# A change to a kernel

A Trainium2 kernel in Tile. Each change is traced through the code before it is run; then its result is given, and at the end why.

## The inputs

From the reference program:

~~~python
D_MODEL = 1024
BATCH = 1
SEQ = 1024
DEPTH = 1
SSD_EXPAND = 2
D_INNER = SSD_EXPAND * D_MODEL
SSD_HEAD_DIM = 64
SSD_HEADS = D_INNER // SSD_HEAD_DIM
SSD_GROUPS = 4
SSD_HEADS_PER_GROUP = SSD_HEADS // SSD_GROUPS
SSD_STATE = 128
SSD_CONV = 4
SSD_CHUNK = 128
SSD_CONV_DIM = D_INNER + 2 * SSD_GROUPS * SSD_STATE
MLA_HEADS = 16
MLA_Q_LORA = 256
MLA_KV_LORA = 128
MLA_NOPE = 64
MLA_ROPE = 32
MLA_QK_DIM = MLA_NOPE + MLA_ROPE
MLA_V_DIM = 64
MLA_WIDTH = MLA_HEADS * MLA_V_DIM
ROPE_THETA = 10000.0
ATTN_Q_BLOCK = 128
D_FF = 2816
FFN_CONV = 3
NORM_EPS = 1e-6
OFF_Z = D_INNER
OFF_XBC = OFF_Z + SSD_CONV_DIM
OFF_DT = OFF_XBC + SSD_HEADS
OFF_QA = OFF_DT + MLA_Q_LORA
OFF_KVA = OFF_QA + MLA_KV_LORA
OFF_KR = OFF_KVA + MLA_ROPE
IN_COLS = OFF_KR + 2 * D_MODEL
kernel_name = "hybrid_ssd_mla_gated_convffn"
~~~

The reference program's inputs, by name, type and shape:

~~~text
x: float32 [1, 1024, 1024]
norm_mix_g: float32 [1, 1024]
w_in: float32 [1, 1024, 7616]
conv_ssd_w: float32 [1, 4, 3072]
conv_ssd_b: float32 [1, 3072]
dt_bias: float32 [1, 32]
a_log: float32 [1, 32]
d_skip: float32 [1, 32]
ssd_norm_g: float32 [1, 2048]
w_ssd_proj: float32 [1, 2048, 1024]
q_a_norm_g: float32 [1, 256]
w_uq: float32 [1, 256, 1536]
kv_a_norm_g: float32 [1, 128]
w_ukv: float32 [1, 128, 2048]
q_norm_g: float32 [1, 96]
k_norm_g: float32 [1, 96]
w_mla_proj: float32 [1, 1024, 1024]
gate_b: float32 [1, 2048]
w_o: float32 [1, 1024, 1024]
norm_ffn_g: float32 [1, 1024]
w_up: float32 [1, 1024, 5632]
conv_ffn_w: float32 [1, 3, 5632]
conv_ffn_b: float32 [1, 5632]
w_down: float32 [1, 2816, 1024]
~~~

## The kernel

This version passes the check below. Parts that the changes do not touch are left out, as marked.

~~~python
from contextlib import ExitStack
import numpy as np
import concourse.bass as bass
import concourse.tile as tile
from concourse import mybir
from concourse._compat import with_exitstack
F32 = mybir.dt.float32
F32R = mybir.dt.float32r
I32 = mybir.dt.int32
AF = mybir.ActivationFunctionType
ALU = mybir.AluOpType
AX = mybir.AxisListType
PSUM = bass.MemoryType.PSUM
P = 128
T = 1024
NT = T // P
D = 1024
KD = D // P
EPS = 1e-6
NEG = -1.0e30
HEADS = 32
GROUPS = 4
MH = 16
FFT = 22
QSCALE = 96.0 ** -0.5
CG_MIX = 0
CG_CONVW = CG_MIX + 8
CG_CONVB = CG_CONVW + 24 * 4
CG_GATEB = CG_CONVB + 24
CG_SSDG = CG_GATEB + 16
CG_DSKIP = CG_SSDG + 16
CG_QA = CG_DSKIP + 16
CG_KVA = CG_QA + 2
CG_QG = CG_KVA + 1
CG_KG = CG_QG + 1
CG_FFNG = CG_KG + 1
CG_FW = CG_FFNG + 8
CG_FB = CG_FW + 44 * 3
CG_DTB = CG_FB + 44
CG_ALOG = CG_DTB + 32
CG_QR = CG_ALOG + 32
CG_KR = CG_QR + 32
NCOL = CG_KR + 32
CC_ID = 0
CC_TRI = CC_ID + 128
CC_ONE = CC_TRI + 128
NCON = CC_ONE + 128
PACE = (
# ... lines 49 to 58 left out
WARM = 16
@with_exitstack
def tile_hybrid_layer(ctx: ExitStack, tc: tile.TileContext, x, cols, cons, w_main, w_small, w_uq, w_ukv,
                      w_ssd, w_mla, w_o, w_up, w_down, out, pace=PACE):
    nc = tc.nc
    V, S, G, PE = nc.vector, nc.scalar, nc.gpsimd, nc.tensor
    const = ctx.enter_context(tc.tile_pool(name="const", bufs=1))
    dram = ctx.enter_context(tc.tile_pool(name="dram", bufs=1, space=bass.MemoryType.DRAM))
    wpool = ctx.enter_context(tc.tile_pool(name="wpool", bufs=2))
    lt = ctx.enter_context(tc.tile_pool(name="lt", bufs=3))
    hp = ctx.enter_context(tc.tile_pool(name="hp", bufs=16))
    pl = ctx.enter_context(tc.tile_pool(name="pl", bufs=2, space=PSUM))
    ac_d = dram.tile([HEADS, T], F32, name="ac_d")
    at_d = dram.tile([D, T], F32, name="at_d")
    l_d = dram.tile([MH, T], F32, name="l_d")
    y_d = dram.tile([2 * D, T], F32, name="y_d")
    z_d = dram.tile([2 * D, T], F32, name="z_d")
    g_d = dram.tile([2 * D, T], F32, name="g_d")
    m_d = dram.tile([D, T], F32, name="m_d")
    x2_d = dram.tile([T, D], F32, name="x2_d")
    cl = const.tile([P, NCOL], F32, name="cl")
    cn = const.tile([P, NCON], F32, name="cn")
# ... lines 81 to 83 left out
    hgb = const.tile([P, 16], F32, name="hgb")
    hds = const.tile([P, 16], F32, name="hds")
    qg = const.tile([P, 1], F32, name="qg")
    dtt = const.tile([P, NT, HEADS], F32, name="dtt")
    dte = const.tile([P, NT, HEADS], F32, name="dte")
    acum = const.tile([P, NT, HEADS], F32, name="acum")
    cdec = const.tile([P, NT, HEADS], F32, name="cdec")
    def col(c):
        return cl[:, c:c + 1]
    def hs_(half):
        return slice(half * 512, half * 512 + 512)
    def rsqrt_mean(dst, ss, n):
        w = dst.shape[1]
        v = const.tile([P, 32], F32, name="rsv", bufs=1)[:, 0:w]
        a = const.tile([P, 32], F32, name="rsa", bufs=1)[:, 0:w]
        V.tensor_scalar(v, ss, 1.0 / n, EPS, op0=ALU.mult, op1=ALU.add)
        V.tensor_scalar(dst.bitcast(I32), v.bitcast(I32), 1, None, op0=ALU.logical_shift_right)
        V.tensor_scalar(dst.bitcast(I32), dst.bitcast(I32), -1.0, float(0x5F3759DF), op0=ALU.mult, op1=ALU.add)
        for _ in range(3):
            V.scalar_tensor_tensor(a, dst, -0.5, v, op0=ALU.mult, op1=ALU.mult)
            V.tensor_tensor(a, a, dst, op=ALU.mult)
            V.scalar_tensor_tensor(dst, a, 1.5, dst, op0=ALU.add, op1=ALU.mult)
    def split(raw, hi, lo, eng=None):
        S.copy(hi, raw)
        (eng or V).tensor_sub(lo, raw, hi.bitcast(F32))
    w_eng = [G]
    def load_split(src, n, hi, lo):
        raw = wpool.tile([P, 512], F32, name="wraw", bufs=2)[:, 0:n]
        nc.sync.dma_start(out=raw, in_=src)
        split(raw, hi, lo, w_eng[0])
    def load_w(src, shape):
        hi = wpool.tile(shape, F32R, name="whi")
        lo = wpool.tile(shape, F32R, name="wlo")
        n = shape[1] // 2
        for j in range(2):
            s = slice(j * n, (j + 1) * n)
            flat = "p a b -> p (a b)"
            load_split(src[:, s, :].rearrange(flat), 512, hi[:, s, :].rearrange(flat), lo[:, s, :].rearrange(flat))
        return hi, lo
    def mm3(ps, a, b, first, last, **more):
        (ah, al), (bh, bl) = a, b
        PE.matmul(ps, lhsT=ah, rhs=bh, start=first, stop=False, **more)
        PE.matmul(ps, lhsT=ah, rhs=bl, start=False, stop=False, **more)
        PE.matmul(ps, lhsT=al, rhs=bh, start=False, stop=last, **more)
    def act_tile():
        return hp.tile([P, 2, 512], F32R, name="h")
    def load_act(src, r0, s):
        raw = lt.tile([P, 512], F32, name="lt")
        nc.sync.dma_start(out=raw, in_=src[r0:r0 + P, s])
        t = act_tile()
        split(raw, t[:, 0, :], t[:, 1, :])
        return t
    def steps(ws, acts, ps, ks, n):
        for k in ks:
            hi, lo = ws[k // KD]
            mm3(ps, (hi[:, k % KD, :], lo[:, k % KD, :]), (acts[k][:, 0, :], acts[k][:, 1, :]), k == 0, k == n - 1)
            yield True
    def lin_tile():
        return pl.tile([P, 512], F32, name="lin")
    def drain(gens):
        for g in gens:
            for _ in g:
                pass
    background = []
    places = [0]
    def advance(n):
        while n > 0 and background:
            r = next(background[0], None)
            if r is None:
                background.pop(0)
            elif not r:
                return
            else:
                n -= 1
    def fill():
        i = places[0]
        places[0] += 1
        advance(int(pace[i], 36) if i < len(pace) else 0)
    def flush(left=0):
        while len(background) > left:
            for _ in background[0]:
                assert _
            background.pop(0)
    def norm(tiles, outs, pool, ss=None, junk=None, group=1, alternate=None):
        for i0 in range(0, 4, group):
            st = pool.tile([P, 4, group], F32, name="nst")
# ... lines 170 to 194 left out
    def transposed(tiles, k, gcol, psp, name="tps"):
        ps = psp.tile([P, 512], F32, name=name)
        for i in range(4):
            PE.transpose(ps[:, i * P:(i + 1) * P], tiles[i][:, k * P:(k + 1) * P], ident)
        t = act_tile()
        S.activation(t[:, 0, :], ps, AF.Copy, scale=col(gcol + k))
        V.scalar_tensor_tensor(t[:, 1, :], ps, col(gcol + k), t[:, 0, :].bitcast(F32),
                               op0=ALU.mult, op1=ALU.subtract)
        return t
    mctx = ctx.enter_context(ExitStack())
    mp = mctx.enter_context(tc.tile_pool(name="mp", bufs=1))
    qah = mp.tile([P, 2, T], F32R, name="qah")
    qal = mp.tile([P, 2, T], F32R, name="qal")
    kvh = mp.tile([P, T], F32R, name="kvh")
    kvl = mp.tile([P, T], F32R, name="kvl")
    krr = mp.tile([P, NT, 32], F32, name="krr")
    krs = mp.tile([P, NT], F32, name="krs")
    rq = mp.tile([P, 4, NT, 16], F32, name="rq")
    h = [[], []]
    at = []
    def load_at(k, s, pool, name):
        raw = pool.tile([P, 512], F32, name=name, bufs=3)
        nc.sync.dma_start(out=raw, in_=at_d[k * P:(k + 1) * P, s])
        t = act_tile()
        split(raw, t[:, 0, :], t[:, 1, :])
        return t
    gate0 = []
    def gate_tile(ct):
        w = gate0[0] if ct == 0 else load_w(w_main[40 + ct], [P, KD, P])
        for half in range(2):
            while len(h[half]) < KD:
                yield False
            ps = lin_tile()
            yield from steps([w], h[half], ps, range(KD), KD)
            gt = lt.tile([P, 512], F32, name="lt")
            S.activation(gt, ps, AF.Tanh, bias=hgb[:, ct:ct + 1], scale=0.5)
            nc.sync.dma_start(out=g_d[ct * P:(ct + 1) * P, hs_(half)], in_=gt)
    pend = []
    def later():
        while pend:
            pend.pop(0)()
    def z_tiles(*cts):
        ws = [load_w(w_main[ct], [P, KD, P]) for ct in cts]
        for half in range(2):
            for w, ct in zip(ws, cts):
                ps = lin_tile()
                for k, _ in enumerate(steps([w], h[half], ps, range(KD), KD)):
                    if half and cts[-1] == 15 and k % 2 == 0:
                        at.append(load_at(len(at), hs_(0), dp, "rb"))
                    yield True
                zt = lt.tile([P, 512], F32, name="lt")
                S.activation(zt, ps, AF.Tanh, scale=0.5)
                V.scalar_tensor_tensor(zt, zt, 1.0, ps, op0=ALU.add, op1=ALU.mult)
                later()
                nc.sync.dma_start(out=z_d[ct * P:(ct + 1) * P, hs_(half)], in_=zt)
    background += [gate_tile(c) for c in range(16)] + [z_tiles(c) for c in range(11)]
    bctx = ExitStack()
    bp = bctx.enter_context(tc.tile_pool(name="bp", bufs=1))
    bps = bctx.enter_context(tc.tile_pool(name="bps", bufs=2, space=PSUM))
    with tc.tile_pool(name="ap", bufs=2) as apool, tc.tile_pool(name="bls", bufs=4, space=PSUM) as bls:
        sm = bp.tile([P, NT, 448], F32, name="sm")
        sq = sm.rearrange("p a b -> p (a b)")
        sq = [sq[:, 1536:2560], sq[:, 2560:3584]]
        xs = [apool.tile([P, D], F32, name="xt", bufs=8) for _ in range(NT)]
        ws = [(bp.tile([P, 2, 448], F32R, name="shi", bufs=4), bp.tile([P, 2, 448], F32R, name="slo", bufs=4))
# ... lines 260 to 265 left out
        def small_load(k):
            raws.append(apool.tile([P, 448], F32, name="wsraw", bufs=3) if k % 5 > 1 else
                        wpool.tile([P, 512], F32, name="wraw", bufs=2)[:, 0:448])
            nc.sync.dma_start(out=raws[k], in_=w_small[:, k, :])
# ... lines 270 to 274 left out
        def small_split(k):
            hi, lo = ws[k // 2]
            S.copy(hi[:, k % 2, :], raws[k])
            G.tensor_sub(lo[:, k % 2, :], raws[k], hi[:, k % 2, :].bitcast(F32))
            if k + 5 < KD:
                small_load(k + 5)
        ss = bp.tile([P, 2, NT], F32, name="lss")
        def small(half, k, banks):
            hi, lo = ws[k // 2]
            for i in range(4):
                tk = slice(i * P, (i + 1) * P)
                mm3(banks[i][:, :448], (h[half][k][:, 0, tk], h[half][k][:, 1, tk]), (hi[:, k % 2, :], lo[:, k % 2, :]),
                    k == 0, k == KD - 1)
        for _ in range(WARM):
            PE.transpose(bps.tile([P, 512], F32, name="tps")[:, 0:P], ident, ident)
        n0, n1 = [norm(xs[i:i + 4], xs[i:i + 4], apool, junk=sq, group=4) for i in (0, 4)]
        for _ in range(4):
# ... lines 292 to 294 left out
        for half in range(2):
            tiles = xs[4 * half:4 * half + 4]
            banks = [bls.tile([P, 512], F32, name="bl") for _ in range(4)]
# ... lines 298 to 318 left out
            for i in range(4):
                t = 4 * half + i
                S.copy(sm[:, t, :], banks[i][:, :448])
                junk = bp.tile([P, 384], F32, name="ljunk", bufs=1)
# ... lines 323 to 329 left out
    rr = bp.tile([P, 2, NT], F32, name="lrr")
# ... lines 331 to 338 left out
    for half in range(2):
        for b in range(3):
            fill()
            ps = bps.tile([P, 512], F32, name="tps")
# ... lines 343 to 349 left out
    bq = bctx.enter_context(tc.tile_pool(name="bq", bufs=1))
    tabs = bq.tile([P, 256], F32, name="tabs")
# ... lines 352 to 354 left out
    rk = bq.tile([P, 4, NT, 16], F32, name="rk")
# ... lines 356 to 363 left out
    sq = bq.tile([P, NT, 32], F32, name="krsq")
    V.tensor_tensor(sq, kr, kr, op=ALU.mult)
    V.tensor_reduce(krs, sq, axis=AX.X, op=ALU.add)
    tmp = bq.tile([P, NT, 16], F32, name="krtmp")
# ... lines 368 to 373 left out
    v = bq.tile([P, NT, HEADS], F32, name="dv")
    e = bq.tile([P, NT, HEADS], F32, name="de")
    u = bq.tile([P, NT, HEADS], F32, name="du")
# ... lines 377 to 379 left out
    V.tensor_tensor(e, e, v, op=ALU.min)
    S.activation(e, e, AF.Exp)
    V.tensor_scalar(u, e, 2.0, None, op0=ALU.add)
    V.reciprocal(u, u)
    V.tensor_tensor(e, e, u, op=ALU.mult)
    V.tensor_tensor(u, e, e, op=ALU.mult)
# ... lines 386 to 388 left out
    V.scalar_tensor_tensor(dtt, dtt, 1.0, e, op0=ALU.add, op1=ALU.mult)
    V.tensor_scalar(v, v, 0.0, None, op0=ALU.max)
    V.scalar_tensor_tensor(dtt, dtt, 2.0, v, op0=ALU.mult, op1=ALU.add)
    ea = bq.tile([P, HEADS], F32, name="ea")
# ... lines 393 to 396 left out
    ps = bps.tile([P, 512], F32, name="tps")
    PE.matmul(ps[:, 0:256], lhsT=tri, rhs=va, start=True, stop=True)
    S.copy(acum.rearrange("p t h -> p (t h)"), ps[:, 0:256])
    ps = bps.tile([P, 512], F32, name="tps")
    PE.matmul(ps[:, 0:256], lhsT=ones, rhs=va, start=True, stop=True)
    tot = bq.tile([P, NT * HEADS], F32, name="tot")
# ... lines 403 to 406 left out
    V.tensor_scalar(dtt, dtt, 0.5, None, op0=ALU.mult)
    V.scalar_tensor_tensor(dte.rearrange("p t h -> p (t h)"), tot, 0.25, dtt.rearrange("p t h -> p (t h)"),
                           op0=ALU.mult, op1=ALU.mult)
    act_ = bq.tile([HEADS, T], F32, name="act_")
    for half in range(2):
        fill()
        ps = bps.tile([P, 512], F32, name="tps")
# ... lines 414 to 418 left out
    with tc.tile_pool(name="cp", bufs=2) as cp, tc.tile_pool(name="pss", bufs=4, space=PSUM) as pss, \
            tc.tile_pool(name="psv", bufs=2, space=PSUM) as psv:
        negw = cp.tile([P, 512], F32, name="negw", bufs=1)
        nc.sync.dma_start(out=negw, in_=cons[:, NCON + 256:NCON + 768])
        negt = cp.tile([P, P], F32, name="negt", bufs=1)
        V.tensor_scalar(negt, tri, -NEG, NEG, op0=ALU.mult, op1=ALU.add)
        nid = cp.tile([P, P], F32R, name="nid", bufs=1)
        V.tensor_scalar(nid, ident, -1.0, None, op0=ALU.mult)
        mcol = [cp.tile([P, 100], F32R, name=f"mc{hd}", bufs=1) for hd in range(2)]
# ... lines 428 to 431 left out
        def qkv_steps(pr):
            lo = cp.tile([P, 640], F32R, name="wql", bufs=1)
            hi = cp.tile([P, 640], F32R, name="wqh", bufs=1)
            load_split(w_uq[pr].rearrange("p k n -> p (k n)"), 384, hi[:, 0:384], lo[:, 0:384])
            load_split(w_ukv[pr], 256, hi[:, 384:640], lo[:, 384:640])
            vt = cp.tile([P, NT, 128], F32, name="vt")
            halves = []
            qkv[pr] = (halves, vt)
            for half in range(2):
                qk = cp.tile([P, 4, 4, 97], F32, name="qk")
# ... lines 442 to 444 left out
                ss = cp.tile([P, 4, 4], F32, name="qss")
                for t in range(4):
# ... lines 447 to 455 left out
                    if t % 2:
                        t2 = slice(t - 1, t + 1)
                        sqt = cp.tile([P, 512], F32, name="sqt", bufs=1)
# ... lines 459 to 468 left out
                rr = cp.tile([P, 4, 4], F32, name="qrr")
                rsqrt_mean(rr.rearrange("p t h -> p (t h)"), ss.rearrange("p t h -> p (t h)"), 96)
                for hd in range(2):
# ... lines 472 to 479 left out
                    ra = cp.tile([P, 4, 16], F32, name="ra")
                    rb = cp.tile([P, 4, 16], F32, name="rb")
# ... lines 482 to 488 left out
        def bank():
            return pss.tile([P, 512], F32, name="s")
        def qk_transposed(pr, half, hd, kind):
            qk = qkv[pr][0][half]
            g = (qg if kind == "q" else col(CG_KG))[0:97]
            ps = bank()
            for i in range(4):
                PE.transpose(ps[0:97, i * P:(i + 1) * P], qk[:, i, hd if kind == "q" else 2 + hd, :], ident)
            th = cp.tile([97, 512], F32R, name=f"{kind}h{half}")
            tl = cp.tile([97, 512], F32R, name=f"{kind}l{half}")
            S.activation(th, ps[0:97], AF.Copy, scale=g)
            V.scalar_tensor_tensor(tl, ps[0:97], g, th.bitcast(F32), op0=ALU.mult, op1=ALU.subtract)
            qkvT[pr, half, hd, kind] = (th, tl)
        def maxima(pr, half, hd):
            qh = qkvT[pr, half, hd, "q"][0]
            nm = cp.tile([P, 2, 4], F32, name="nm")
# ... lines 505 to 529 left out
        def key_block(pr, half, j, hd, accs):
# ... lines 531 to 539 left out
            e = cp.tile([P, 512], F32, name="e", bufs=6)
            S.activation(e[:, c0:512], ps[:, 0:w], AF.Exp)
            if j == 0:
                accs.append(cp.tile([P, 512], F32, name="acc"))
# ... lines 544 to 547 left out
        def values(pr, j, es, c0, pv, first, last):
            vt = qkv[pr][1]
            for hd in range(2):
                PE.matmul(pv[hd * 64:(hd + 1) * 64, c0:512], lhsT=vt[:, j, hd * 64:(hd + 1) * 64],
                          rhs=es[hd][:, c0:512], start=first, stop=last)
        def output(pr, half, accs, pv):
            ao = cp.tile([P, 512], F32, name="ao", bufs=1)
# ... lines 555 to 560 left out
            lr = cp.tile([P, 512], F32, name="e", bufs=6)
# ... lines 562 to 565 left out
        def chain(*gens):
            for g in gens:
                yield from g
        def transposes(pr, half):
            for kind in ("k", "q"):
                for hd in range(2):
                    qk_transposed(pr, half, hd, kind)
                    yield
        def both(pr, half):
            a, b = maxima(pr, half, 0), maxima(pr, half, 1)
            for _ in range(5):
                for g in (a, b):
                    next(g, None)
                    yield
        SIDE = [[1, 1, 1, 1, 1, 1, 1, 1, 2, 2, 2, 2], [1] * 10 + [0] * 1 + [2] * 7 + [0] * 6]
        def attention():
            for g, n in ((qkv_steps(0), 10), (transposes(0, 0), 4), (both(0, 0), 10)):
                for _ in range(n):
                    fill()
                    next(g, None)
            queue = []
            def value_step():
                pr, half, j, es, pv, accs = queue.pop(0)
                last = j == 4 * half + 3
                values(pr, j, es, max(0, j - 4 * half) * P, pv, j == 0, last)
                if last:
                    fill()
                    output(pr, half, accs, pv)
            for pr in range(npair):
                for half in range(2):
                    if half == 0:
                        side = chain(transposes(pr, 1), both(pr, 1))
                    elif pr + 1 < npair:
                        side = chain(qkv_steps(pr + 1), transposes(pr + 1, 0), both(pr + 1, 0))
                    else:
                        side = iter(())
                    todo = iter(SIDE[half])
                    def aside():
                        for _ in range(next(todo)):
                            fill()
                            next(side, None)
                    pv = psv.tile([P, 512], F32, name="pv")
                    accs = []
                    for j in range(4 * half + 4):
                        es = []
                        for hd in range(2):
                            fill()
                            es.append(key_block(pr, half, j, hd, accs))
                            aside()
                        queue.append((pr, half, j, es, pv, accs))
                        if len(queue) > 2:
                            fill()
                            value_step()
                        aside()
                    for _ in side:
                        fill()
            while queue:
                fill()
                value_step()
        attention()
        flush()
        lv = l_d.rearrange("h (c t) -> (h c) t", t=P)
        ls = cp.tile([P, 512], F32, name="e", bufs=6)[:, 0:P]
        nc.sync.dma_start(out=ls, in_=lv)
        V.reciprocal(ls, ls)
        nc.sync.dma_start(out=lv, in_=ls)
# ... lines 632 to 634 left out
    with tc.tile_pool(name="dp", bufs=2) as dp, tc.tile_pool(name="psx", bufs=1, space=PSUM) as psx, \
            tc.tile_pool(name="psy", bufs=1, space=PSUM) as psy:
        chan = {}
        finished = [0]
        abcs, zts = [], []
        def abc_load(n):
            if n < GROUPS * NT:
                g, c = divmod(n, NT)
                t = dp.tile([P, 8, P], F32, name="abc", bufs=3)
                nc.scalar.dma_start(out=t, in_=ac_d[8 * g:8 * g + 8, c * P:(c + 1) * P].partition_broadcast(P))
                abcs.append(t)
        def z_load(n):
            if n < GROUPS * NT:
                g, c = divmod(n, NT)
                t = dp.tile([P, 4, P], F32, name="zt")
                nc.scalar.dma_start(out=t, in_=z_d[4 * g * P:4 * (g + 1) * P, c * P:(c + 1) * P]
                                    .rearrange("(j p) t -> p j t", p=P))
                zts.append(t)
        def conv_tile(ct, c):
            w = load_w(w_main[16 + ct], [P, KD, P])
            raw = dp.tile([P, T + 3], F32, name="craw")
            G.memset(raw[:, 0:3], 0.0)
            cw = CG_CONVW + 4 * ct
            for half in range(2):
                ps = lin_tile()
                yield from steps([w], h[half], ps, range(KD), KD)
                S.copy(raw[:, 3 + half * 512:3 + half * 512 + 512], ps)
                later()
            S.activation(c, raw[:, 3:T + 3], AF.Identity, bias=col(CG_CONVB + ct), scale=col(cw + 3))
            for k in range(3):
                V.scalar_tensor_tensor(c, raw[:, k:k + T], col(cw + k), c, op0=ALU.mult, op1=ALU.add)
            def silu():
                th = raw[:, 0:T]
                S.activation(th, c, AF.Tanh, scale=0.5)
                V.scalar_tensor_tensor(c, th, 1.0, c, op0=ALU.add, op1=ALU.mult)
            pend.append(silu)
        def conv_group(g):
            for n in (16, 20):
                chan[n + g] = dp.tile([P, T], F32, name="chan", bufs=4)
                yield from conv_tile(n + g, chan[n + g])
            while finished[0] < g - 1:
                yield False
            chan[g] = dp.tile([P, 4, T], F32, name="xg")
            for j in range(4):
                yield from conv_tile(4 * g + j, chan[g][:, j, :])
        def ssd_inputs(g, c):
            Bt, Ct, xs = chan[16 + g], chan[20 + g], chan[g]
            cs = slice(c * P, (c + 1) * P)
            hs = slice(8 * g, 8 * g + 8)
            abc_load(g * NT + c + 1)
            abc = abcs.pop(0)
            xp = psx.tile([P, 512], F32, name="xp")
            for j in range(4):
                PE.transpose(xp[:, j * P:(j + 1) * P], xs[:, j, cs], ident)
            sp = psx.tile([P, 512], F32, name="sp")
            PE.matmul(sp[:, 0:P], lhsT=Bt[:, cs], rhs=Ct[:, cs], start=True, stop=True)
            if c < NT - 1:
                PE.transpose(sp[:, 256:384], Bt[:, cs], ident)
            sm = dp.tile([P, P], F32, name="sm_")
            V.scalar_tensor_tensor(sm, sp[:, 0:P], 0.25, tri, op0=ALU.mult, op1=ALU.mult)
            seg = dp.tile([P, 8, P], F32, name="seg")
            for hd in range(8):
                S.activation(seg[:, hd, :], abc[:, hd, :], AF.Relu, bias=acum[:, c, 8 * g + hd:8 * g + hd + 1],
                             scale=-1.0)
            S.activation(seg, seg, AF.Exp, scale=-1.0)
            V.tensor_tensor(seg, seg, sm.unsqueeze(1).broadcast_to([P, 8, P]), op=ALU.mult)
            xv = xp.rearrange("p (h d) -> p h d", d=64)
            xdt = dp.tile([P, 512], F32, name="xdt")
            V.tensor_tensor(xdt.rearrange("p (h d) -> p h d", d=64), xv,
                            dtt[:, c, hs].unsqueeze(2).broadcast_to([P, 8, 64]), op=ALU.mult)
            xde = bt = None
            if c < NT - 1:
                xde = dp.tile([P, 512], F32, name="xde")
                V.tensor_tensor(xde.rearrange("p (h d) -> p h d", d=64), xv,
                                dte[:, c, hs].unsqueeze(2).broadcast_to([P, 8, 64]), op=ALU.mult)
                bt = dp.tile([P, P], F32, name="bt")
                V.tensor_copy(bt, sp[:, 256:384])
            if c > 0:
                S.activation(abc, abc, AF.Exp)
                V.tensor_tensor(abc, abc, Ct[:, cs].unsqueeze(1).broadcast_to([P, 8, P]), op=ALU.mult)
            return abc, seg, xdt, xde, bt
        def ssd_state(g, c, inp, st):
            hs = slice(8 * g, 8 * g + 8)
            _, _, _, xde, bt = inp
            sn = psx.tile([P, 512], F32, name="sn")
            PE.matmul(sn, lhsT=bt, rhs=xde, start=True, stop=True)
            nst = dp.tile([P, 512], F32, name="st", bufs=3)
            if c == 0:
                S.copy(nst, sn)
            else:
                G.tensor_tensor(nst.rearrange("p (h d) -> p h d", d=64), st.rearrange("p (h d) -> p h d", d=64),
                                cdec[:, c, hs].unsqueeze(2).broadcast_to([P, 8, 64]), op=ALU.mult)
                V.tensor_tensor(nst, nst, sn, op=ALU.add)
            return nst
        def ssd_output(g, c, inp, st):
            abc, seg, xdt, _, _ = inp
            cs = slice(c * P, (c + 1) * P)
            yp = psy.tile([P, 512], F32, name="yp", bufs=2)
            for j in range(4):
# ... lines 734 to 737 left out
                if c > 0:
                    for e in range(2):
                        hd = 2 * j + e
                        PE.matmul(yp[64 * e:64 * e + 64, j * P:(j + 1) * P], lhsT=st[:, hd * 64:(hd + 1) * 64],
                                  rhs=abc[:, hd, :], start=False, stop=True)
            x = chan[g]
            z_load(g * NT + c + 1)
            for j in range(4):
                V.scalar_tensor_tensor(x[:, j, cs], x[:, j, cs], hds[:, 4 * g + j:4 * g + j + 1],
                                       yp[:, j * P:(j + 1) * P], op0=ALU.mult, op1=ALU.add)
            V.scalar_tensor_tensor(x[:, :, cs], zts.pop(0), 0.5, x[:, :, cs], op0=ALU.mult, op1=ALU.mult)
        sums = {}
        def ssd_squares(g, c):
            if c % 4 == 0:
                sums[g, c // 4] = dp.tile([P, 512], F32, name="sqs")
            sq = dp.tile([P, 4, P], F32, name="sq_", bufs=1)
            S.activation(sq, chan[g][:, :, c * P:(c + 1) * P], AF.Square)
            G.tensor_tensor(sq[:, 0:2, :], sq[:, 0:2, :], sq[:, 2:4, :], op=ALU.add)
            G.tensor_tensor(sums[g, c // 4][:, (c % 4) * P:(c % 4 + 1) * P], sq[:, 0, :], sq[:, 1, :], op=ALU.add)
        def ssd_steps(g):
            st = None
            nxt = ssd_inputs(g, 0)
            yield
            for c in range(NT):
                inp = nxt
                nst = None
                if c < NT - 1:
                    nst = ssd_state(g, c, inp, st)
                    if c:
                        ssd_squares(g, c - 1)
                    yield
                    nxt = ssd_inputs(g, c + 1)
                    yield
                else:
                    ssd_squares(g, c - 1)
                ssd_output(g, c, inp, st)
                st = nst
                yield
        def ssd_finish(g, half):
            x, s = chan[g], hs_(half)
            if half:
                ssd_squares(g, NT - 1)
            np_ = psy.tile([P, 512], F32, name="np_")
            for i in range(4):
                PE.matmul(np_[:, i:i + 1], lhsT=sums[g, half][:, i * P:(i + 1) * P], rhs=ones[:, 0:1],
                          start=True, stop=True)
            rr = dp.tile([P, 4], F32, name="grr")
            rsqrt_mean(rr, np_[:, 0:4], 512)
            yield
            np_ = psy.tile([P, 512], F32, name="np_")
            for i in range(4):
                PE.matmul(np_[:, i * P:(i + 1) * P], lhsT=rr[:, i:i + 1].broadcast_to([P, P]), rhs=ident,
                          start=True, stop=True)
            for j in range(4):
                V.scalar_tensor_tensor(x[:, j, s], x[:, j, s], col(CG_SSDG + 4 * g + j), np_,
                                       op0=ALU.mult, op1=ALU.mult)
                r0 = (4 * g + j) * P
                if g == GROUPS - 1 and half == 0:
                    t = act_tile()
                    split(x[:, j, s], t[:, 0, :], t[:, 1, :])
                    ya0[4 * g + j] = t
                else:
                    nc.sync.dma_start(out=y_d[r0:r0 + P, s], in_=x[:, j, s])
            if half:
                finished[0] = g + 1
            yield
        stores = []
        def normalize(n):
            if stores:
                nc.sync.dma_start(out=stores[0][0], in_=stores[0][1])
                stores.pop()
            if n < 16:
                k, s = n // 2, hs_(n % 2)
                raw, rb = [dp.tile([P, 512], F32, name="rb", bufs=3) for _ in range(2)]
                nc.sync.dma_start(out=raw, in_=at_d[k * P:(k + 1) * P, s])
                for hd in range(2):
                    nc.sync.dma_start(out=rb[64 * hd:64 * hd + 64, :], in_=l_d[2 * k + hd, s].partition_broadcast(64))
                G.tensor_tensor(raw, raw, rb, op=ALU.mult)
                stores.append((at_d[k * P:(k + 1) * P, s], raw))
        def mla_tiles():
            at1 = []
            def one(w, ct, half):
                s = hs_(half)
                gt = dp.tile([P, 512], F32, name="rb", bufs=3)
                nc.sync.dma_start(out=gt, in_=g_d[(8 + ct) * P:(9 + ct) * P, s])
                ps = lin_tile()
                for k, _ in enumerate(steps([w], (at, at1)[half], ps, range(KD), KD)):
                    if len(at1) < 8 and k % 4 == 0:
                        at1.append(load_at(len(at1), hs_(1), lt, "lt"))
                    yield True
                V.scalar_tensor_tensor(gt, gt, 1.0, ps, op0=ALU.add, op1=ALU.mult)
                nc.sync.dma_start(out=m_d[ct * P:(ct + 1) * P, s], in_=gt)
            for ct in range(4):
                yield from one(load_w(w_mla[ct], [P, KD, P]), ct, 0)
            for ct in range(4, 8):
                w = load_w(w_mla[ct], [P, KD, P])
                for half in range(2):
                    yield from one(w, ct, half)
            for ct in range(4):
                yield from one(load_w(w_mla[ct], [P, KD, P]), ct, 1)
                ya0[ct] = load_act(y_d, ct * P, hs_(0))
        def first_ssd_tile():
            ws = [load_w(w_ssd[0, kp], [P, KD, P]) for kp in range(2)]
            ps = lin_tile()
            head.append(ps)
            for k in range(4, 12):
                ya0[k] = load_act(y_d, k * P, hs_(0))
            order = [0, 1, 2, 3, 12, 13, 14, 15, 4, 5, 6, 7, 8, 9, 10, 11]
            for n, k in enumerate(order):
                while ya0[k] is None:
                    yield False
# ... lines 849 to 852 left out
        drain([conv_group(0)])
        later()
        z_load(0)
        background.append(z_tiles(11))
        fins = []
        for g in range(GROUPS):
            if g + 1 < GROUPS:
                background += [conv_group(g + 1), z_tiles(*((12,), (13,), (14, 15))[g])]
            else:
                background += [mla_tiles()]
            advance(8 if g else 14)
            n = (106, 104, 128, 112)[g]
            for u, _ in enumerate(ssd_steps(g)):
                advance((u + 1) * n // 23 - u * n // 23)
                if u % 2 and fins and next(fins[0], 0) == 0:
                    fins.pop(0)
                if u % 3 == 1 and (g < 2 or g == 2 and u == 1):
                    normalize(8 * g + u // 3)
                if u == 12:
                    fins.append(ssd_finish(g, 0))
            fins.append(ssd_finish(g, 1))
            if g + 1 < GROUPS:
                flush(1 if g < 2 else 0)
                later()
        w_eng[0] = V
        background.append(first_ssd_tile())
        while fins:
            advance(4)
            if next(fins[0], 0) == 0:
                fins.pop(0)
        flush()
    uctx = ExitStack()
    psd = uctx.enter_context(tc.tile_pool(name="psd", bufs=6, space=PSUM))
    upctx = uctx.enter_context(ExitStack())
    up = upctx.enter_context(tc.tile_pool(name="up", bufs=1))
# ... lines 888 to 892 left out
    def w_raw(q):
        q.r1 = up.tile([P, KD, P], F32, name="ur1", bufs=2)
        q.r2 = up.tile([P, KD, P], F32, name="ur2", bufs=2)
        nc.sync.dma_start(out=q.r1, in_=w_up[q.j])
        nc.sync.dma_start(out=q.r2, in_=w_up[FFT + q.j])
    def w_tiles(n, wide=True):
        if n < 2:
            return wpool.tile([P, KD, P], F32R, name="whi"), wpool.tile([P, KD, P], F32R, name="wlo")
        k = KD if wide else 4
        return (ux[0].tile([P, k, P], F32R, name=f"xhi{n}", bufs=1), ux[0].tile([P, k, P], F32R, name=f"xlo{n}", bufs=1))
    def w_split(raw, hl, eng):
        hi, lo = [t[:, 0:raw.shape[1], :].rearrange(flat) for t in hl]
        r = raw.rearrange(flat)
        S.copy(hi, r)
        eng.tensor_sub(lo, r, hi.bitcast(F32))
        return hl
    def w_first(q):
        q.a = w_split(q.r1, w_tiles(0), G)
    def w_sums(q, t=None):
        q.s = t or up.tile([P, KD, P], F32, name="us", bufs=1)
        G.tensor_tensor(q.s[:, 0:4, :], q.r2[:, 0:4, :], q.r2[:, 4:8, :], op=ALU.add)
        G.tensor_tensor(q.s[:, 4:8, :], q.s[:, 0:4, :], q.r1[:, 0:4, :], op=ALU.subtract)
        G.tensor_tensor(q.r2[:, 0:4, :], q.r1[:, 0:4, :], q.r2[:, 0:4, :], op=ALU.subtract)
        G.tensor_tensor(q.r1[:, 4:8, :], q.r1[:, 4:8, :], q.s[:, 4:8, :], op=ALU.subtract)
    def w_second(q, eng=None):
        q.b = w_split(q.s, w_tiles(1), eng or G)
    def w_third(q):
        q.c = w_split(q.r2, w_tiles(2), V)
    def w_fourth(q, n=3):
        q.d = w_split(q.r1[:, 4:8, :], w_tiles(n, n == 1), V)
    def bank6():
        return psd.tile([P, 512], F32, name="dps")
    BQ = {n: [None] * 4 for n in ("11", "21", "22", "t1", "t2", "t3", "t4")}
    with tc.tile_pool(name="ep", bufs=2) as ep:
        x2b = []
        with tc.tile_pool(name="em", bufs=2) as em:
            x2ss = []
            def h2_raw(k, half):
                big = x2b[half]
                ps = bank6()
                for i in range(4):
                    PE.transpose(ps[:, i * P:(i + 1) * P], big[:, i, k * P:(k + 1) * P], ident)
                v = big[:, :, k * P:(k + 1) * P]
                p3 = ps.rearrange("p (i c) -> p i c", c=P)
                if half:
                    S.activation(v, p3, AF.Copy, scale=col(CG_FFNG + k))
                else:
                    V.tensor_scalar(v, p3, col(CG_FFNG + k), None, op0=ALU.mult)
                return v
            def quarter(name, i, v, t, eng):
                hi, lo = [t[:, n, :].rearrange("p (i c) -> p i c", c=P) for n in range(2)]
                S.copy(hi, v)
                eng.tensor_sub(lo, v, hi.bitcast(F32))
                BQ[name][i] = t
# ... lines 947 to 950 left out
            def hp_tiles():
                return [act_tile().rearrange("p a (b c) -> p (a b) c", c=P) for _ in range(2)]
            for half in range(2):
# ... lines 954 to 959 left out
                for ct in range(8):
                    gt = em.tile([P, 512], F32, name="gt")
                    nc.scalar.dma_start(out=gt, in_=g_d[ct * P:(ct + 1) * P, s])
                    mt = em.tile([P, 512], F32, name="mt")
# ... lines 964 to 971 left out
                    m = em.tile([P, 2, 512], F32R, name="m", bufs=8)
# ... lines 973 to 978 left out
                big = ep.tile([P, 4, D], F32, name="x2")
# ... lines 980 to 983 left out
                sq4 = ep.tile([P, 4, 4], F32, name="sq4")
                x2ss.append(sq4)
                nq = 0
                for cq in range(4):
                    banks = [bank6() for _ in range(4)]
                    qs = slice(cq * 256, (cq + 1) * 256)
                    for kp in range(2):
# ... lines 991 to 1001 left out
                        for i in range(4):
# ... lines 1003 to 1008 left out
                            if kp:
                                V.tensor_tensor(big[:, i, qs], ps, big[:, i, qs], op=ALU.add)
                                junk = em.tile([P, 256], F32, name="junk", bufs=1)
# ... lines 1012 to 1020 left out
        tp = tpctx.enter_context(tc.tile_pool(name="tp", bufs=12, side="right"))
        a_d = dram.tile([FFT * P, T], F32, name="a_d")
        def product(ps, hl, c0, name, first, last):
            hi, lo = hl
            for i in range(4):
                b = BQ[name][i]
                mm3(ps, (hi[:, c0 + i, :], lo[:, c0 + i, :]), (b[:, 0, :], b[:, 1, :]), first and i == 0, last and i == 3,
                    skip_group_check=True)
                yield True
        def p12(q, x=None):
            q.x = x or lin_tile()
            q.y = bank6()
            yield from product(q.x, q.a, 0, "11", True, True)
            yield from product(q.y, q.a, 4, "21", True, True)
        def gate_row(q):
            q.ug = up.tile([P, T + 2], F32, name="ug", bufs=2)
            G.memset(q.ug[:, 0:2], 0.0)
        def c11(q):
            s1 = lt.tile([P, 512], F32, name="lt")
            S.copy(s1, q.x)
            V.tensor_tensor(q.ug[:, 2:514], q.y, s1, op=ALU.add)
        def p5(q):
            q.z = bank6()
            drain([product(q.z, q.b, 0, "t1", True, True)])
        def p6(q, sums=True):
            drain([product(q.x, q.b, 4, "t2", False, True)])
            q.s2 = lt.tile([P, 512], F32, name="lt")
            S.copy(q.s2, q.x)
            if sums:
                both_sums(q)
        def both_sums(q):
            q.q = lt.tile([P, 512], F32, name="lt")
            V.tensor_tensor(q.q, q.z, q.s2, op=ALU.add)
        def p7(q):
            q.y = bank6()
            drain([product(q.y, q.c, 0, "t3", True, True)])
        def value_row(q):
            q.uv = ux[0].tile([P, T + 2], F32, name="uv", bufs=2)
            G.memset(q.uv[:, 0:2], 0.0)
        def c22(q):
            value_row(q)
            V.tensor_tensor(q.uv[:, 514:1026], q.y, q.q, op=ALU.add)
        def conv(q, kind, u):
            c = ux[0].tile([P, T], F32, name=f"uc{kind}", bufs=2 - kind)
            ct = kind * FFT + q.j
            cw = CG_FW + 3 * ct
            S.activation(c, u[:, 2:T + 2], AF.Identity, bias=col(CG_FB + ct), scale=col(cw + 2))
            for k in range(2):
                V.scalar_tensor_tensor(c, u[:, k:k + T], col(cw + k), c, op0=ALU.mult, op1=ALU.add)
            return c
        def p3(q):
            drain([product(q.z, q.d, 0, "22", False, True)])
            V.tensor_tensor(q.ug[:, 514:1026], q.z, q.s2, op=ALU.add)
        def gate(q):
            q.gate = conv(q, 0, q.ug)
            S.activation(q.gate, q.gate, AF.Silu)
        def p4(q):
            drain([product(q.y, q.e or q.c, 0 if q.e else 4, "t4", False, True)])
        def c21(q):
            V.tensor_tensor(q.uv[:, 2:514], q.y, q.s2, op=ALU.add)
        def value(q):
            c = conv(q, 1, q.uv)
            V.tensor_tensor(q.gate, q.gate, c, op=ALU.mult)
            nc.sync.dma_start(out=a_d[q.j * P:(q.j + 1) * P, :], in_=q.gate)
# ... lines 1085 to 1092 left out
        drain([norm(x1, x1, ep, x2ss[1], group=4, alternate=True)])
# ... lines 1094 to 1098 left out
        def low(left=0):
            while len(late) > left:
                lo, v, hi, name, i, t = late.pop(0)
                V.tensor_sub(lo, v, hi.bitcast(F32))
                BQ[name][i] = t
        def job(name, i, v, t, minuend=None, subtrahend=None):
            if minuend is not None:
                V.tensor_tensor(v, minuend, subtrahend, op=ALU.subtract)
            hi, lo = [t[:, n, :].rearrange("p (i c) -> p i c", c=P) for n in range(2)]
            S.copy(hi, v)
            late.append((lo, v, hi, name, i, t))
            low(1)
        def tq():
            return tp.tile([P, 2, 512], F32R, name="tq")
# ... lines 1113 to 1133 left out
        def sums(q):
            q.q = q.ug[:, 514:1026]
            V.tensor_tensor(q.q, q.z, q.s2, op=ALU.add)
# ... lines 1137 to 1139 left out
        st = up.tile([P, KD, P], F32R, name="us", bufs=1)
# ... lines 1141 to 1152 left out
        V.tensor_tensor(q0.q, q0.y, q0.q, op=ALU.add)
# ... lines 1154 to 1157 left out
        V.tensor_tensor(q1.q, q1.y, q1.q, op=ALU.add)
# ... lines 1159 to 1161 left out
    ux[0] = upctx.enter_context(tc.tile_pool(name="ux", bufs=1))
# ... lines 1163 to 1181 left out
    def first_acts(k):
        raw = up.tile([P, KD, P], F32, name=f"ur{1 + k % 2}", bufs=2).rearrange(rows)
        nc.sync.dma_start(out=raw, in_=a_d[k * P:(k + 1) * P, :])
        first.append([tp.tile([P, 2, 512], F32R, name="tq").rearrange(rows) for _ in range(2)])
        split(raw, *first[k])
# ... lines 1187 to 1230 left out
    with tc.tile_pool(name="fp", bufs=6) as fp:
        for ch in range(2):
            banks = [bank6() if t < 6 else lin_tile() for t in range(NT)]
            xrs = []
            for kp in range(FFT // 2):
                wh, wl = load_w(w_down[ch, kp], [P, 2, 512])
                if kp == FFT // 2 - 2:
                    for t in range(NT):
                        xrs.append(fp.tile([P, 512], F32, name="xr", bufs=8))
                        nc.sync.dma_start(out=xrs[t], in_=x2_d[t * P:(t + 1) * P, ch * 512:(ch + 1) * 512])
                pair = []
                for k in range(2 * kp, 2 * kp + 2):
# ... lines 1243 to 1245 left out
                    ar = fp.tile([P, T], F32, name="ar")
                    nc.sync.dma_start(out=ar, in_=a_d[k * P:(k + 1) * P, :])
                    hi = hp.tile([P, T], F32R, name="h")
                    lo = hp.tile([P, T], F32R, name="h")
# ... lines 1250 to 1264 left out
    for n, ins in enumerate(nc.cur_bb.bb.instructions):
        if ins.engine == mybir.EngineType.PE or \
                (n < start_end or strict <= n < strict_end) and ins.engine != mybir.EngineType.SP:
            if ins.engine in prev:
                tc.add_manual_dep(ins, prev[ins.engine], mybir.DependencyInfo(
                    mybir.DependencyClass.NoSync, mybir.DependencyReason.DATA), reason="order")
            prev[ins.engine] = ins.name
def _tiles(w):
    k, n = w.shape
    return np.ascontiguousarray(w.reshape(k // P, P, n // P, P).transpose(2, 1, 0, 3))
def _cols(v):
    return v.reshape(-1, P).T
# ... lines 1277 to 1283 left out
    def qk_col(g):
        return np.concatenate([g[:64], np.ones(64, f)])[:, None]
    def row(v):
        return np.broadcast_to(v[None, :], (P, v.shape[0]))
# ... lines 1288 to 1308 left out
        np.eye(P, dtype=f),
# ... lines 1310 to 1328 left out
def kernel(**inputs):
# ... lines 1330 to 1333 left out
    for name, v in _layout(inputs).items():
        arrays[f"in_{name}"] = v
        args.append(nc.dram_tensor(f"in_{name}", v.shape, F32, kind="ExternalInput").ap())
    o = nc.dram_tensor("out_0", (T, D), F32, kind="ExternalOutput").ap()
# ... lines 1338 to 1342 left out
~~~

## The check

Each version is built for the chip and then run in the instruction-level simulator with its race detector on. The run must end, and the outputs must be finite and agree with the reference within bounds. A version can fail by a data race, a semaphore race, a deadlock, NaN or inf, wrong values, a read of memory that it has not written, or a refusal by the build. The simulator fills memory that was never written with NaN and refuses most reads of bytes that still belong to an earlier tile. Tile gives a tile its slot at its first write; tiles of one tag take their slots in the order in which the code first writes them, while other ready work may be reordered; a deadlock over slots is found when the kernel is built.

## Change 1, to the kernel above

~~~diff
--- before.py
+++ after.py
@@ -94,8 +94,8 @@
         return slice(half * 512, half * 512 + 512)
     def rsqrt_mean(dst, ss, n):
         w = dst.shape[1]
-        v = const.tile([P, 32], F32, name="rsv", bufs=1)[:, 0:w]
-        a = const.tile([P, 32], F32, name="rsa", bufs=1)[:, 0:w]
+        v = const.tile([P, 16], F32, name="rsv", bufs=1)[:, 0:w]
+        a = const.tile([P, 16], F32, name="rsa", bufs=1)[:, 0:w]
         V.tensor_scalar(v, ss, 1.0 / n, EPS, op0=ALU.mult, op1=ALU.add)
         V.tensor_scalar(dst.bitcast(I32), v.bitcast(I32), 1, None, op0=ALU.logical_shift_right)
         V.tensor_scalar(dst.bitcast(I32), dst.bitcast(I32), -1.0, float(0x5F3759DF), op0=ALU.mult, op1=ALU.add)
@@ -103,6 +103,12 @@
             V.scalar_tensor_tensor(a, dst, -0.5, v, op0=ALU.mult, op1=ALU.mult)
             V.tensor_tensor(a, a, dst, op=ALU.mult)
             V.scalar_tensor_tensor(dst, a, 1.5, dst, op0=ALU.add, op1=ALU.mult)
+    def behind(name):
+        ins = nc.cur_bb.bb.instructions[-1]
+        if name:
+            tc.add_manual_dep(ins, name, mybir.DependencyInfo(
+                mybir.DependencyClass.NoSync, mybir.DependencyReason.DATA), reason="order")
+        return ins.name
     def split(raw, hi, lo, eng=None):
         S.copy(hi, raw)
         (eng or V).tensor_sub(lo, raw, hi.bitcast(F32))
@@ -624,11 +630,6 @@
                 value_step()
         attention()
         flush()
-        lv = l_d.rearrange("h (c t) -> (h c) t", t=P)
-        ls = cp.tile([P, 512], F32, name="e", bufs=6)[:, 0:P]
-        nc.sync.dma_start(out=ls, in_=lv)
-        V.reciprocal(ls, ls)
-        nc.sync.dma_start(out=lv, in_=ls)
     mctx.close()
     ya0 = [None] * 16
     head = []
@@ -637,6 +638,10 @@
         chan = {}
         finished = [0]
         abcs, zts = [], []
+        craws = [dp.tile([P, T + 3], F32, name="craw") for _ in range(2)]
+        for raw in craws:
+            G.memset(raw[:, 0:3], 0.0)
+        turn = [0]
         def abc_load(n):
             if n < GROUPS * NT:
                 g, c = divmod(n, NT)
@@ -652,8 +657,8 @@
                 zts.append(t)
         def conv_tile(ct, c):
             w = load_w(w_main[16 + ct], [P, KD, P])
-            raw = dp.tile([P, T + 3], F32, name="craw")
-            G.memset(raw[:, 0:3], 0.0)
+            raw = craws[turn[0] % 2]
+            turn[0] += 1
             cw = CG_CONVW + 4 * ct
             for half in range(2):
                 ps = lin_tile()
@@ -664,7 +669,7 @@
             for k in range(3):
                 V.scalar_tensor_tensor(c, raw[:, k:k + T], col(cw + k), c, op0=ALU.mult, op1=ALU.add)
             def silu():
-                th = raw[:, 0:T]
+                th = raw[:, 3:T + 3]
                 S.activation(th, c, AF.Tanh, scale=0.5)
                 V.scalar_tensor_tensor(c, th, 1.0, c, op0=ALU.add, op1=ALU.mult)
             pend.append(silu)
@@ -718,7 +723,7 @@
             _, _, _, xde, bt = inp
             sn = psx.tile([P, 512], F32, name="sn")
             PE.matmul(sn, lhsT=bt, rhs=xde, start=True, stop=True)
-            nst = dp.tile([P, 512], F32, name="st", bufs=3)
+            nst = dp.tile([P, 512], F32, name="st")
             if c == 0:
                 S.copy(nst, sn)
             else:
@@ -747,6 +752,7 @@
                                        yp[:, j * P:(j + 1) * P], op0=ALU.mult, op1=ALU.add)
             V.scalar_tensor_tensor(x[:, :, cs], zts.pop(0), 0.5, x[:, :, cs], op0=ALU.mult, op1=ALU.mult)
         sums = {}
+        squared = [None]
         def ssd_squares(g, c):
             if c % 4 == 0:
                 sums[g, c // 4] = dp.tile([P, 512], F32, name="sqs")
@@ -754,6 +760,7 @@
             S.activation(sq, chan[g][:, :, c * P:(c + 1) * P], AF.Square)
             G.tensor_tensor(sq[:, 0:2, :], sq[:, 0:2, :], sq[:, 2:4, :], op=ALU.add)
             G.tensor_tensor(sums[g, c // 4][:, (c % 4) * P:(c % 4 + 1) * P], sq[:, 0, :], sq[:, 1, :], op=ALU.add)
+            squared[0] = behind(None)
         def ssd_steps(g):
             st = None
             nxt = ssd_inputs(g, 0)
@@ -777,12 +784,14 @@
             x, s = chan[g], hs_(half)
             if half:
                 ssd_squares(g, NT - 1)
+                yield
             np_ = psy.tile([P, 512], F32, name="np_")
             for i in range(4):
                 PE.matmul(np_[:, i:i + 1], lhsT=sums[g, half][:, i * P:(i + 1) * P], rhs=ones[:, 0:1],
                           start=True, stop=True)
             rr = dp.tile([P, 4], F32, name="grr")
             rsqrt_mean(rr, np_[:, 0:4], 512)
+            yield
             yield
             np_ = psy.tile([P, 512], F32, name="np_")
             for i in range(4):
@@ -801,24 +810,31 @@
             if half:
                 finished[0] = g + 1
             yield
-        stores = []
+        loaded, stores = [], []
         def normalize(n):
             if stores:
                 nc.sync.dma_start(out=stores[0][0], in_=stores[0][1])
                 stores.pop()
+            if loaded:
+                raw, rb, dst = loaded.pop()
+                G.tensor_tensor(raw, raw, rb, op=ALU.mult)
+                behind(squared[0])
+                stores.append((dst, raw))
             if n < 16:
                 k, s = n // 2, hs_(n % 2)
-                raw, rb = [dp.tile([P, 512], F32, name="rb", bufs=3) for _ in range(2)]
+                raw = dp.tile([P, 512], F32, name="rb", bufs=3)
+                rb = dp.tile([P, 512], F32, name="nb")
                 nc.sync.dma_start(out=raw, in_=at_d[k * P:(k + 1) * P, s])
                 for hd in range(2):
                     nc.sync.dma_start(out=rb[64 * hd:64 * hd + 64, :], in_=l_d[2 * k + hd, s].partition_broadcast(64))
-                G.tensor_tensor(raw, raw, rb, op=ALU.mult)
-                stores.append((at_d[k * P:(k + 1) * P, s], raw))
+                loaded.append((raw, rb, at_d[k * P:(k + 1) * P, s]))
         def mla_tiles():
             at1 = []
             def one(w, ct, half):
                 s = hs_(half)
-                gt = dp.tile([P, 512], F32, name="rb", bufs=3)
+                n = turn[0] = turn[0] + 1
+                gt = dp.tile([P, 512], F32, name="rb", bufs=3) if n % 5 < 3 else \
+                    dp.tile([P, T], F32, name="chan", bufs=4)[:, 0:512]
                 nc.sync.dma_start(out=gt, in_=g_d[(8 + ct) * P:(9 + ct) * P, s])
                 ps = lin_tile()
                 for k, _ in enumerate(steps([w], (at, at1)[half], ps, range(KD), KD)):
@@ -850,7 +866,16 @@
                 mm3(ps, (hi[:, k % KD, :], lo[:, k % KD, :]), (ya0[k][:, 0, :], ya0[k][:, 1, :]), n == 0, n == 15)
                 yield True
         abc_load(0)
-        drain([conv_group(0)])
+        ls = dp.tile([P, P], F32, name="bt")
+        lv = l_d.rearrange("h (c t) -> (h c) t", t=P)
+        for n, _ in enumerate(conv_group(0)):
+            if n == 17:
+                nc.sync.dma_start(out=ls, in_=lv)
+            if n == 33:
+                name = [ins for ins in nc.cur_bb.bb.instructions if ins.engine == mybir.EngineType.DVE][-1].name
+                V.reciprocal(ls, ls)
+                behind(name)
+                nc.sync.dma_start(out=lv, in_=ls)
         later()
         z_load(0)
         background.append(z_tiles(11))
@@ -866,9 +891,9 @@
                 advance((u + 1) * n // 23 - u * n // 23)
                 if u % 2 and fins and next(fins[0], 0) == 0:
                     fins.pop(0)
-                if u % 3 == 1 and (g < 2 or g == 2 and u == 1):
+                if u % 3 == 1 and (g < 2 or g == 2 and u < 5):
                     normalize(8 * g + u // 3)
-                if u == 12:
+                if u == 14:
                     fins.append(ssd_finish(g, 0))
             fins.append(ssd_finish(g, 1))
             if g + 1 < GROUPS:
~~~

### Trace

1. The hunks, in order.
- `rsqrt_mean`: `rsv` and `rsa` in `const` shrink from 32 to 16 columns.
- `behind(name)`: a NoSync edge from the newest traced instruction to `name`; returns the newest one's name.
- The reciprocal of `l_d` leaves the `cp` phase, where it used an `e` tile.
- `craws`: two `craw` tiles are made once, with columns 0:3 zeroed once; `turn` counts uses.
- `conv_tile` takes `craws[turn[0] % 2]`; `silu` writes `raw[:, 3:T + 3]` instead of `raw[:, 0:T]`.
- `st` goes from 3 slots to 2.
- `ssd_squares` records its last instruction. `ssd_finish` gains a yield after its squares and one after the `rsqrt_mean`.
- `normalize` becomes three stages (load, multiply, store), with `rb` for data and a new tag `nb`, 2 slots.
- `mla_tiles`: some `gt` tiles use tag `chan`.
- The reciprocal reappears inside the drain of `conv_group(0)`, in a `bt` tile.
- `normalize` also runs at u=4 of group 2; the first-half finish is appended at u=14.

2. Does any caller need more than 16 columns? `qrr` is [P,4,4], flattened to 16. `grr` is 4. `lrr` is [P,2,NT], at most 16 in total. The calls for `lrr` are in left-out lines; the visible tiles `nst` and `sq4` are at most 16 wide. Nothing printed exceeds 16.

3. Is `behind` used on the right instruction? `add_manual_dep(ins, name, ...)` has the argument order of the kernel's last loop, `tc.add_manual_dep(ins, prev[ins.engine], ...)`. In `normalize` the newest instruction is the `G.tensor_tensor`, and `squared[0]` names an earlier `G` instruction: same engine, backward edge, hence no cycle. In the first call nothing is loaded, so no edge is asked for. For the reciprocal, `name` is the last DVE instruction before it, also backward. A NoSync edge carries no data here; tile accesses still get their own tracked waits.

4. `craw`. Tile 0 uses `craws[0]`, tile 1 `craws[1]`, tile 2 `craws[0]` again. Could the padding be spoiled? `S.copy` writes columns 3:515 and 515:1027; the new `th` writes 3:1027. Columns 0:3 stay zero through all 24 tiles. Could a pended `silu` of tile 0 land after tile 2's copy? Tile 1 calls `later()` after its first copy, which runs it; `z_tiles` also does, and a `later()` follows each flush in the group loop. Tile 2's copy therefore comes later in the code, and its WAR wait against the `silu` accesses is tracked.

5. Moved reciprocal. `conv_group(0)` yields 6 × 16 = 96 times, so n=17 and n=33 are both reached. The DMA at 17 writes all of `ls` [128,128] from `lv`, which is (16·8) × 128. The reciprocal then rewrites `ls` and the store returns it. The removed block's waits (`l_d` store, load, reciprocal, store, later reads) all recur as tracked tile accesses, and the first `normalize` is in the group loop, after this drain. `ls` is released before the `bt` tag is pressed: it has two slots and its store depends on no SSD work.

6. `normalize`. `ssd_steps` yields 1 + 7·3 + 1 = 23 times, u=0..22; u%3==1 gives u=1,4,...,22, eight calls a group. Groups 0 and 1 load n=0..15. Call 16 (g=2, u=1) stores 14 and multiplies 15; call 17 (u=4) stores 15. Nothing is stranded.
 Slots at call n: data n-2 being stored, n-1 multiplied, n loading: three `rb`. `nb` holds n-1 and n: two. Each wait is for work earlier in the code.
 Does a reader come before the last store? `load_at` runs in the second half of `z_tiles(14, 15)`, after 16 (z 13) + 96 (conv) + 16 steps. By u=4 only 8 + 27 = 35 steps have been advanced. It comes later.

7. `st` with two slots. Trip c writes nst(c) while nst(c-1) is read by `ssd_output(g, c)`. nst(c-2) was last read by `ssd_output(g, c-1)`, already issued on PE. At c=2 nst(0) is free; at c=6 nst(4) is. The next group's first takes nst(5)'s slot. Two suffice, also with PE held in code order.

8. `ssd_finish`. u=13 is the yield after state of c=4, which contains squares of chunk 3; the generator appended at u=14 first runs at u=15, so `sums[g,0]` is whole. It takes steps at 15, 17, 19 and is popped at 21. The half-1 generator needs five calls: u=1,3,5,7,9 of the next group, setting `finished` at u=7, and is gone before u=15. `sums[g,1]` is read at u=3, before u=16 of that group needs its slot.
 Does the later `finished` trip `assert _` in `flush`? `conv_group(2)` and `conv_group(3)` may yield False before u=7, which merely ends an `advance`; at flush the flag is set. `np_` has one bank, but only `fins[0]` runs, so two finishes never interleave there.

9. Last group and the 16 `h` slots. At u=19 about 105 steps of `mla_tiles` have been advanced; `at` is fully used at step 88. So `ya0[0]` and `ya0[12..15]`, then 1, 2, 3, take the eight `at` slots, and 4..11 follow `at1`, whose use ends at 128. The closing loop advances 5 × 4 = 20, then flush; `ya0[12..15]` are set, so the printed `yield False` is not met. Part of `first_ssd_tile` is left out.

10. `gt` on `chan`. `turn[0]` is 24 after the conv tiles, so n=25..27 use `rb`, 28 and 29 `chan`, and so on. The four slots hold groups 2 and 3; group 2's two are free after its inputs at u=20, group 3's until its own end. Could a third `gt` wait on group 3's and block PE? Slots come from a free pool, so it takes one that an earlier `gt` gave back after its store. The DMA writes 0:512 and only 0:512 is read.

11. Space in the `dp` phase, bytes per partition.
 `abc` 12288, `zt` 4096, `craw` 8256, `chan` 16384, `xg` 32768, `sm_` 1024, `seg` 8192, `xdt` 4096, `xde` 4096, `bt` 1024, `st` 4096, `sqs` 4096, `sq_` 2048, `grr` 64, `rb` 6144, `nb` 4096: 112768.
 `wpool` 20480, `lt` 6144, `hp` 65536.
 `const`: `cl` 1984, `cn` 1536, `hgb` and `hds` 128, `qg` 32, four [P,8,32] 4096, `rsv` and `rsa` 128: 7904.
 Total 212832 against 208 KiB = 212992, which the Trainium skill's SBUF page gives as approximately usable. Almost nothing remains. Lines 81 to 83 are left out, so a further small tile there cannot be excluded; the printed sum fits.

12. PSUM: `lin` 2, `xp`, `sp`, `sn` 3, `yp` 2, `np_` 1: eight banks, unchanged.

13. No fault follows from the printed lines. The riskiest new access is the reused `craw` padding, closed by `th = raw[:, 3:T + 3]`; the riskiest resource is the thin SBUF margin, followed by `gt` in `chan`. The forecast is a pass, with a refusal over space as the main alternative.

Verdict before the run: it passes the check (chance of passing: 86 in 100).

### Result

The version produced NaN or inf.

~~~text
NonfiniteError: z_d_76 has 16384 nan elements, 25%
~~~

## Trying a fix

The message counts 16384 NaNs, 25%: one of the four 128 by 128 blocks of a `z_load` from `z_d`. Group 2's last `ssd_output`, before the flush, loads group 3's first chunk, rows of z tiles 12 to 15. The added `ssd_finish` yields set `finished` at u=7. `conv_group` then yields False after two tiles: group 1 loses 4 steps, group 2 loses 8. That read follows 130-8=122 steps; storing tile 15's first half needs 12+96+16 steps and one more resume, 125. Tile 15 is unwritten. Before the change it needed 121 of 130. The repair must place the read after the writes without depending on pace. Loading across groups after `flush` and `later` does so and keeps the new yields; a larger count would only rebalance it.

~~~diff
--- before.py
+++ after.py
@@ -747,5 +747,6 @@
                                   rhs=abc[:, hd, :], start=False, stop=True)
             x = chan[g]
-            z_load(g * NT + c + 1)
+            if c < NT - 1:
+                z_load(g * NT + c + 1)
             for j in range(4):
                 V.scalar_tensor_tensor(x[:, j, cs], x[:, j, cs], hds[:, 4 * g + j:4 * g + j + 1],
@@ -900,4 +901,5 @@
                 flush(1 if g < 2 else 0)
                 later()
+                z_load((g + 1) * NT)
         w_eng[0] = V
         background.append(first_ssd_tile())
~~~

Every z tile of the next group now has its store in the code before the load: tiles 12 and 13 that `flush(1)` may leave belong to group 3, whose load follows the full flush. The list `zts` keeps its order and never holds more than two tiles, so two `zt` slots suffice and space is unchanged. The remaining risk is a later fault hidden by this one, such as slot waits of `gt` in `chan` or the altered instruction order. Chance of passing: 88 in 100.

The patched version passed the check.

The run confirms that the NaNs go once group 3's first load follows the flush; it does not test the step counts, and the patched version was not run on a chip. The patch cures the fault and keeps the added yields. It gives up loading the first z chunk ahead of the previous group's last output at all three borders, although only group 2's needs it: tiles 4 to 11 were already stored in the code.

## Why change 1 failed

Tracking orders a read only behind writes traced before it; a store traced later cannot feed it. In this kernel the background generators decide the tracing order. A chip would read stale DRAM and compute group 3 wrongly (not run). Before the change the finish had two yields, so the flag was set at u=3, before either gate was reached, and `advance` dropped nothing.

The trace in hindsight. Step 8 went wrong. It saw that `conv_group(2)` and `conv_group(3)` may yield False before u=7 and held that this "merely ends an `advance`; at flush the flag is set". It checked only `assert _`. The unused count is thrown away, so background work shifts later. Subtracting the dropped steps would have left `z_tiles(14, 15)` 14 calls against the 17 needed; the passing kernel granted 26. No step asked which background store must precede `z_load(g * NT + c + 1)` at c=7, which crosses into the next group before `flush`.

Step 6 charged `z_tiles(13)` 16 steps in group 2, although group 1 had already run some of them: 12 are left here. Its conclusion about `load_at` still stands.

To carry over. When a change shifts the order in which background work is traced, recount that order. Where it adds yields to a generator that sets a flag other generators poll, include the steps that `advance` drops at each False. Then check that every DRAM store made in the background is still written in the code before its reader.
